# Paged-cache prefetch in the MLA sample attention: two early page groups placed in the idle weight staging buffer, with new slot and semaphore numbering and an earlier key transpose

A Trainium2 kernel in raw Bass, reviewed for correctness before it was run.

## The reference

~~~python
import math
import jax, jax.numpy as jnp
from jax import lax
import numpy as np
D_MODEL = 1024
BATCH = 1
SEQ = 512
DEPTH = 2
DEC_BATCH = 8
DEC_SEQ = 4
PAST_LEN = 4096
PAGE_SIZE = 128
N_A_LAYERS = DEPTH // 2
N_B_LAYERS = DEPTH - N_A_LAYERS
GLA_HEADS = 4
GLA_DK = (D_MODEL // 2) // GLA_HEADS
GLA_DV = D_MODEL // GLA_HEADS
GLA_GATE_RANK = 16
GLA_GATE_TEMP = 16.0
GLA_CHUNK = 64
MLA_HEADS = 8
MLA_NOPE = 128
MLA_ROPE = 64
MLA_V = 128
MLA_Q_RANK = 384
MLA_KV_RANK = 256
ROPE_THETA = 10000.0
Q_BLOCK = 128
FFN_DIM = 2816
CONV_W = 3
EPS = 1e-6
kernel_name = 'yoco_gla_mla_convffn_step'
def rmsnorm(x, g):
    xf = x.astype(jnp.float32)
    y = xf * lax.rsqrt(jnp.mean(xf * xf, axis=-1, keepdims=True) + EPS)
    return (y * g.astype(jnp.float32)).astype(x.dtype)
def rope(x, pos):
    half = x.shape[-1] // 2
    inv = ROPE_THETA ** (-jnp.arange(half, dtype=jnp.float32) / half)
    ang = pos.astype(jnp.float32)[:, None] * inv[None, :]
    ang = ang.reshape((ang.shape[0],) + (1,) * (x.ndim - 3) + (half,))
    cos, sin = jnp.cos(ang), jnp.sin(ang)
    xf = x.astype(jnp.float32)
    x1, x2 = xf[..., :half], xf[..., half:]
    return jnp.concatenate([x1 * cos - x2 * sin, x2 * cos + x1 * sin], axis=-1).astype(x.dtype)
def gla_recurrence(q, k, v, lg, s0):
    B, T, H, _ = q.shape
    C = math.gcd(T, GLA_CHUNK)
    N = T // C
    def to_chunks(a):
        return a.reshape(B, N, C, H, a.shape[-1]).transpose(1, 0, 3, 2, 4).astype(jnp.float32)
    tril = jnp.tril(jnp.ones((C, C), dtype=bool))
    def step(S, inp):
        qc, kc, vc, gc = inp
        b = jnp.cumsum(gc, axis=2)
        b_last = b[:, :, -1:, :]
        qe = qc * jnp.exp(b)
        ke = kc * jnp.exp(-b)
        A = jnp.where(tril, jnp.einsum('bhtk,bhsk->bhts', qe, ke), 0.0)
        o = jnp.einsum('bhts,bhsv->bhtv', A, vc) + jnp.einsum('bhtk,bhkv->bhtv', qe, S)
        S_new = jnp.swapaxes(jnp.exp(b_last), -1, -2) * S + jnp.einsum(
            'bhsk,bhsv->bhkv', kc * jnp.exp(b_last - b), vc)
        return S_new, o
    S, o = lax.scan(step, s0.astype(jnp.float32), (to_chunks(q), to_chunks(k), to_chunks(v), to_chunks(lg)))
    o = o.transpose(1, 0, 3, 2, 4).reshape(B, T, H, v.shape[-1])
    return o.astype(v.dtype), S
def gla_mixer(h, s0, w_q, w_k, w_v, w_gk1, w_gk2, b_gk, w_r, g_norm, w_o):
    B, T, _ = h.shape
    q = (h @ w_q).reshape(B, T, GLA_HEADS, GLA_DK) * (GLA_DK ** -0.5)
    k = (h @ w_k).reshape(B, T, GLA_HEADS, GLA_DK)
    v = (h @ w_v).reshape(B, T, GLA_HEADS, GLA_DV)
    lg = jax.nn.log_sigmoid(((h @ w_gk1) @ w_gk2 + b_gk).astype(jnp.float32)) / GLA_GATE_TEMP
    lg = lg.reshape(B, T, GLA_HEADS, GLA_DK)
    o, s_new = gla_recurrence(q, k, v, lg, s0)
    o = rmsnorm(o, g_norm) * jax.nn.silu((h @ w_r).reshape(B, T, GLA_HEADS, GLA_DV))
    return o.reshape(B, T, GLA_HEADS * GLA_DV) @ w_o, s_new
def mla_attend(q_abs, q_rope, ckv, kr, q_pos, k_pos):
    B, T, H, R = q_abs.shape
    qb = math.gcd(T, Q_BLOCK)
    nb = T // qb
    scale = (MLA_NOPE + MLA_ROPE) ** -0.5
    def blocks(a):
        return jnp.moveaxis(a.reshape((B, nb, qb) + a.shape[2:]), 1, 0)
    def one_block(args):
        qa, qr, qp = args
        s = (jnp.einsum('bqhr,bkr->bhqk', qa, ckv) + jnp.einsum('bqhd,bkd->bhqk', qr, kr)).astype(jnp.float32) * scale
        s = jnp.where((k_pos[None, :] <= qp[:, None])[None, None], s, -jnp.inf)
        pr = jax.nn.softmax(s, axis=-1).astype(ckv.dtype)
        return jnp.einsum('bhqk,bkr->bqhr', pr, ckv)
    o = lax.map(one_block, (blocks(q_abs), blocks(q_rope), q_pos.reshape(nb, qb)))
    return jnp.moveaxis(o, 0, 1).reshape(B, T, H, R)
def mla_mixer(h, q_pos, k_pos, ckv_all, kr_all, w_dq, q_norm, w_uq, w_uk, w_uv, w_o):
    B, T, _ = h.shape
    cq = rmsnorm(h @ w_dq, q_norm)
    q = (cq @ w_uq).reshape(B, T, MLA_HEADS, MLA_NOPE + MLA_ROPE)
    q_nope = q[..., :MLA_NOPE]
    q_rope = rope(q[..., MLA_NOPE:], q_pos)
    q_abs = jnp.einsum('bthn,rhn->bthr', q_nope, w_uk)
    o_lat = mla_attend(q_abs, q_rope, ckv_all, kr_all, q_pos, k_pos)
    o = jnp.einsum('bthr,rhv->bthv', o_lat, w_uv).reshape(B, T, MLA_HEADS * MLA_V)
    return o @ w_o
def conv_ffn(h, buf, w_gate, w_up, conv_w, conv_b, w_down):
    T = h.shape[1]
    u = h @ w_gate
    upad = jnp.concatenate([buf.astype(u.dtype), u], axis=1)
    c = conv_b + sum(conv_w[j] * upad[:, j:j + T] for j in range(CONV_W))
    y = (jax.nn.gelu(c) * (h @ w_up)) @ w_down
    return y, upad[:, -(CONV_W - 1):]
def trunk(x, gla_s0, conv_s0, past_ckv, past_kr, p):
    B, T, _ = x.shape
    n_past = past_ckv.shape[1]
    q_pos = n_past + jnp.arange(T, dtype=jnp.int32)
    k_pos = jnp.arange(n_past + T, dtype=jnp.int32)
    gla_states, conv_bufs = [], []
    ckv_new = kr_new = ckv_all = kr_all = None
    for l in range(DEPTH):
        h = rmsnorm(x, p['norm_mix_pre'][l])
        if l < N_A_LAYERS:
            mix, s_new = gla_mixer(h, gla_s0[l], p['gla_w_q'][l], p['gla_w_k'][l], p['gla_w_v'][l],
                                   p['gla_w_gk1'][l], p['gla_w_gk2'][l], p['gla_b_gk'][l],
                                   p['gla_w_r'][l], p['gla_norm'][l], p['gla_w_o'][l])
            gla_states.append(s_new)
        else:
            if l == N_A_LAYERS:
                hk = rmsnorm(x, p['mla_kv_src_norm'])
                ckv_new = rmsnorm(hk @ p['mla_w_dkv'], p['mla_kv_norm'])
                kr_new = rope(hk @ p['mla_w_kr'], q_pos)
                ckv_all = jnp.concatenate([past_ckv.astype(ckv_new.dtype), ckv_new], axis=1)
                kr_all = jnp.concatenate([past_kr.astype(kr_new.dtype), kr_new], axis=1)
            j = l - N_A_LAYERS
            mix = mla_mixer(h, q_pos, k_pos, ckv_all, kr_all, p['mla_w_dq'][j], p['mla_q_norm'][j],
                            p['mla_w_uq'][j], p['mla_w_uk'], p['mla_w_uv'], p['mla_w_o'][j])
        x = x + rmsnorm(mix, p['norm_mix_post'][l])
        h = rmsnorm(x, p['norm_ffn_pre'][l])
        f, buf = conv_ffn(h, conv_s0[l], p['ffn_w_gate'][l], p['ffn_w_up'][l], p['ffn_conv_w'][l],
                          p['ffn_conv_b'][l], p['ffn_w_down'][l])
        conv_bufs.append(buf)
        x = x + rmsnorm(f, p['norm_ffn_post'][l])
    return x, jnp.stack(gla_states), jnp.stack(conv_bufs), ckv_new, kr_new
def setup_inputs(seed: int = 0) -> dict:
    key = jax.random.key(seed)
    ks = iter(jax.random.split(key, 48))
    f32 = jnp.float32
    def nrm(shape, fan_in):
        return jax.random.normal(next(ks), shape, f32) * (fan_in ** -0.5)
    def gain(shape):
        return 1.0 + 0.05 * jax.random.normal(next(ks), shape, f32)
    n_pages = PAST_LEN // PAGE_SIZE
    n_used = DEC_BATCH * n_pages
    n_pool = n_used + max(1, n_used // 4)
    D, F = D_MODEL, FFN_DIM
    out = {}
    out['x_prompt'] = jax.random.normal(next(ks), (BATCH, SEQ, D), f32)
    out['x_sample'] = jax.random.normal(next(ks), (DEC_BATCH, DEC_SEQ, D), f32)
    out['state_gla'] = 0.5 * jax.random.normal(next(ks), (N_A_LAYERS, DEC_BATCH, GLA_HEADS, GLA_DK, GLA_DV), f32)
    out['state_ffn_conv'] = jax.random.normal(next(ks), (DEPTH, DEC_BATCH, CONV_W - 1, F), f32)
    out['cache_ckv'] = jax.random.normal(next(ks), (n_pool, PAGE_SIZE, MLA_KV_RANK), f32)
    out['cache_krope'] = jax.random.normal(next(ks), (n_pool, PAGE_SIZE, MLA_ROPE), f32)
    out['page_table'] = jax.random.permutation(next(ks), n_pool)[:n_used].reshape(DEC_BATCH, n_pages).astype(jnp.int32)
    out['norm_mix_pre'] = gain((DEPTH, D))
    out['norm_mix_post'] = gain((DEPTH, D))
    out['norm_ffn_pre'] = gain((DEPTH, D))
    out['norm_ffn_post'] = gain((DEPTH, D))
    out['ffn_w_gate'] = nrm((DEPTH, D, F), D)
    out['ffn_w_up'] = nrm((DEPTH, D, F), D)
    out['ffn_conv_w'] = nrm((DEPTH, CONV_W, F), CONV_W)
    out['ffn_conv_b'] = 0.02 * jax.random.normal(next(ks), (DEPTH, F), f32)
    out['ffn_w_down'] = nrm((DEPTH, F, D), F)
    A = N_A_LAYERS
    out['gla_w_q'] = nrm((A, D, GLA_HEADS * GLA_DK), D)
    out['gla_w_k'] = nrm((A, D, GLA_HEADS * GLA_DK), D)
    out['gla_w_v'] = nrm((A, D, GLA_HEADS * GLA_DV), D)
    out['gla_w_gk1'] = nrm((A, D, GLA_GATE_RANK), D)
    out['gla_w_gk2'] = nrm((A, GLA_GATE_RANK, GLA_HEADS * GLA_DK), GLA_GATE_RANK)
    out['gla_b_gk'] = 0.1 * jax.random.normal(next(ks), (A, GLA_HEADS * GLA_DK), f32)
    out['gla_w_r'] = nrm((A, D, GLA_HEADS * GLA_DV), D)
    out['gla_norm'] = gain((A, GLA_DV))
    out['gla_w_o'] = nrm((A, GLA_HEADS * GLA_DV, D), GLA_HEADS * GLA_DV)
    Bn = N_B_LAYERS
    out['mla_kv_src_norm'] = gain((D,))
    out['mla_w_dkv'] = nrm((D, MLA_KV_RANK), D)
    out['mla_kv_norm'] = gain((MLA_KV_RANK,))
    out['mla_w_kr'] = nrm((D, MLA_ROPE), D)
    out['mla_w_uk'] = nrm((MLA_KV_RANK, MLA_HEADS, MLA_NOPE), MLA_KV_RANK)
    out['mla_w_uv'] = nrm((MLA_KV_RANK, MLA_HEADS, MLA_V), MLA_KV_RANK)
    out['mla_w_dq'] = nrm((Bn, D, MLA_Q_RANK), D)
    out['mla_q_norm'] = gain((Bn, MLA_Q_RANK))
    out['mla_w_uq'] = nrm((Bn, MLA_Q_RANK, MLA_HEADS * (MLA_NOPE + MLA_ROPE)), MLA_Q_RANK)
    out['mla_w_o'] = nrm((Bn, MLA_HEADS * MLA_V, D), MLA_HEADS * MLA_V)
    return out
def reference(x_prompt, x_sample, state_gla, state_ffn_conv, cache_ckv, cache_krope, page_table,
              norm_mix_pre, norm_mix_post, norm_ffn_pre, norm_ffn_post,
              ffn_w_gate, ffn_w_up, ffn_conv_w, ffn_conv_b, ffn_w_down,
              gla_w_q, gla_w_k, gla_w_v, gla_w_gk1, gla_w_gk2, gla_b_gk, gla_w_r, gla_norm, gla_w_o,
              mla_kv_src_norm, mla_w_dkv, mla_kv_norm, mla_w_kr, mla_w_uk, mla_w_uv,
              mla_w_dq, mla_q_norm, mla_w_uq, mla_w_o):
    p = dict(norm_mix_pre=norm_mix_pre, norm_mix_post=norm_mix_post, norm_ffn_pre=norm_ffn_pre,
             norm_ffn_post=norm_ffn_post, ffn_w_gate=ffn_w_gate, ffn_w_up=ffn_w_up, ffn_conv_w=ffn_conv_w,
             ffn_conv_b=ffn_conv_b, ffn_w_down=ffn_w_down, gla_w_q=gla_w_q, gla_w_k=gla_w_k, gla_w_v=gla_w_v,
             gla_w_gk1=gla_w_gk1, gla_w_gk2=gla_w_gk2, gla_b_gk=gla_b_gk, gla_w_r=gla_w_r, gla_norm=gla_norm,
             gla_w_o=gla_w_o, mla_kv_src_norm=mla_kv_src_norm, mla_w_dkv=mla_w_dkv, mla_kv_norm=mla_kv_norm,
             mla_w_kr=mla_w_kr, mla_w_uk=mla_w_uk, mla_w_uv=mla_w_uv, mla_w_dq=mla_w_dq, mla_q_norm=mla_q_norm,
             mla_w_uq=mla_w_uq, mla_w_o=mla_w_o)
    bp = x_prompt.shape[0]
    gla0_p = jnp.zeros((N_A_LAYERS, bp, GLA_HEADS, GLA_DK, GLA_DV), jnp.float32)
    conv0_p = jnp.zeros((DEPTH, bp, CONV_W - 1, FFN_DIM), x_prompt.dtype)
    ckv0_p = jnp.zeros((bp, 0, MLA_KV_RANK), x_prompt.dtype)
    kr0_p = jnp.zeros((bp, 0, MLA_ROPE), x_prompt.dtype)
    y_prompt, gla_p, conv_p, ckv_p, kr_p = trunk(x_prompt, gla0_p, conv0_p, ckv0_p, kr0_p, p)
    bd = x_sample.shape[0]
    past_ckv = cache_ckv[page_table].reshape(bd, -1, MLA_KV_RANK)
    past_kr = cache_krope[page_table].reshape(bd, -1, MLA_ROPE)
    y_sample, gla_s, conv_s, ckv_s, kr_s = trunk(x_sample, state_gla, state_ffn_conv, past_ckv, past_kr, p)
    return (y_prompt, y_sample, gla_p, gla_s, conv_p, conv_s, ckv_p, ckv_s, kr_p, kr_s)
_drawn_inputs = setup_inputs
def setup_inputs(seed=0):
    import zlib
    import numpy as np
    out = dict(_drawn_inputs(seed))
    spreads = {}
    factors = {'ffn_conv_b': 3.292}
    for name, (base, spread) in spreads.items():
        noise = np.random.default_rng([zlib.crc32(name.encode()), seed]).standard_normal(out[name].shape)
        drawn = base * np.exp(spread * noise) if base else spread * noise
        out[name] = __import__('jax').numpy.asarray(drawn.astype(out[name].dtype))
    for name, factor in factors.items():
        out[name] = (out[name] * factor).astype(out[name].dtype)
    return out
~~~

## The kernel before

This version passed the check below.

Parts that the change does not touch are left out, as marked.

~~~python
import numpy as np
import concourse.bass as bass
from concourse import mybir
from contextlib import ExitStack
F32 = mybir.dt.float32
F32R = mybir.dt.float32r
U32 = mybir.dt.uint32
I32 = mybir.dt.int32
ALU = mybir.AluOpType
ACT = mybir.ActivationFunctionType
AX = mybir.AxisListType
P = 128
D = 1024
DC = D // P
SEQ, NSEQ, TS = 512, 8, 4
NS = NSEQ * TS
NT = SEQ + NS
HALF = NT // 2
DEPTH = 2
H_G, DK, DV = 4, 128, 256
CH = 64
NCH = SEQ // CH
TILES = SEQ // P
RANK = 16
GATE_TEMP = 16.0
H_M, NOPE, ROPE, VD = 8, 128, 64, 128
QR, KVR = 384, 256
QC, KC = QR // P, KVR // P
FF = 2816
FC = FF // P
PAST, PAGE = 4096, 128
NPG = PAST // PAGE
ROW = KVR + ROPE
EPS = 1e-6
SCALE = (NOPE + ROPE) ** -0.5
NEG = -1e30
SLOT = FC // 2 * P
GROUP = 4 * 4 * ROW
PCOL = {}
# ... lines 40 to 45 left out
NPAR = _n
PLAIN = 4
PAIRS = FC - PLAIN
GATE_UP = 2 * PLAIN + PAIRS
DIRECT = 2
# ... lines 51 to 54 left out
PRODUCTS = 7
# ... lines 56 to 59 left out
def hi_parts(p):
    return p + (PRODUCTS - 1) * pairs_before(p)
def lo_parts(p):
    return p + 2 * pairs_before(p)
SQ_BASE = [0, 8, 16, 24, 32, 40, 42, 45, 53, 61]
SQ_LEN = [8, 8, 8, 8, 8, 2, 3, 8, 8, 8]
class Steps:
    def __init__(self, eng, sem):
        self.eng, self.sem, self.n, self.i, self.per = eng, sem, 0, None, 0
    def up(self):
# ... lines 70 to 73 left out
    def wait(self):
        self.eng.wait_ge(self.sem, self.now())
    def enter(self, i, per):
        self.i, self.per, self.n0 = i, per, self.n
# ... lines 78 to 81 left out
def trunk_program(nc, io):
    ctx = ExitStack()
    with ctx:
        def sem(name):
            return ctx.enter_context(nc.semaphore(name))
# ... lines 87 to 117 left out
        Z = A0 + 34816
        GU = 3 * CH
        GW = TILES * GU + NS
# ... lines 121 to 130 left out
        GT = Z + 80768
# ... lines 132 to 140 left out
        S = at("S", GT + 8192, [P, H_G, DV])
# ... lines 142 to 156 left out
        E = Z + 95744
        US = 2 + SEQ
        UW = US + NSEQ * (2 + TS)
        CW = UW - 2
# ... lines 161 to 208 left out
        pst = at("pst", Z + 105728, [P, 4, 32])
        krz = at("krz", krz_off, [P, 2, SEQ])
        qabs = at("qabs", Z + 39168, [P, KC, NSEQ, 32])
        qrz = at("qrz", Z + 49536 + GROUP, [P, 2, NSEQ, 32])
        ckn = at("ckn", Z + 42240, [P, KVR])
        fl = at("fl", Z + 43264, [P, 8, NSEQ])
        hl = at("hl", Z + 32256, [P, 4, 2 * NSEQ])
        flt = at("flt", Z + 43520, [NSEQ, 2, P])
        olat = at("olat", Z + 44544, [P, KC, H_M, NS])
        page_ids = at("page_ids", Z + 44544, [1, NSEQ * NPG], I32)
        nm = at("nm", Z + 46592, [P, NS])
        kr_t = at("kr_t", Z + 25600, [P, 2, SEQ])
        p_t = at("p_t", Z + 29696, [P, 5, P])
        pg_off = [Z + GROUP * k for k in range(5)] + [Z + 49536] + [Z + 67584 + GROUP * k for k in range(8)]
        pg_off = [pg_off[5]] + pg_off[:5] + pg_off[7:10] + [pg_off[6]] + pg_off[10:]
        pages = [at(f"pages{k}", o, [P, 4 * ROW]) for k, o in enumerate(pg_off)]
        k_t = at("k_t", hi_off, [P, 4, KC, SEQ])
        ps = at("ps", Z + 32512, [P, SEQ + NS])
        ob = at("ob", scr_off, [P, NSEQ, KVR])
        assert base + top[0] <= nc.sbuf_usable_end, (base + top[0], nc.sbuf_usable_end)
        lin = ctx.enter_context(nc.psum_tensor("lin", [P, 4, 512], F32))
        px = ctx.enter_context(nc.psum_tensor("px", [P, 4, 512], F32))
        banks = [lin[:, k, :] for k in range(4)] + [px[:, k, :] for k in range(4)]
        def col(name, k=0, n=1):
            return par[:, PCOL[name] + k:PCOL[name] + k + n]
        raw_ready = [sem("raw_ready0"), sem("raw_ready1")]
        w_hi, w_lo = sem("w_hi"), sem("w_lo")
        w_used = sem("w_used")
        evac = sem("evac")
        tile_done = sem("tile_done")
        x_in = [sem(f"x_in{k}") for k in range(4)]
# ... lines 240 to 272 left out
        OPS = 1 + PRODUCTS + FC
        US_ALL = 3 * PLAIN + 5 * PAIRS
# ... lines 275 to 277 left out
        def count(i, base_, per, j):
            return base_ + per * j if i is None else i * (2 * per) + (base_ + per * j)
        by_sample = lambda ap, width: ap.rearrange("p (b t) -> p b t", t=width)
        c_ps = px[:, 0:2, 0:CW // 2]
        two = lambda ap: ap.rearrange("p (a b) -> p a b", a=2)
        u_pads = by_sample(u[:, US:UW], 2 + TS)[:, :, 0:2]
        u_new = by_sample(u[:, US:UW], 2 + TS)[:, :, 2:2 + TS]
        gl_new = by_sample(gl[:, US:UW], 2 + TS)[:, :, 0:TS]
        mla_in, ck_norm, ckh_done, ckl_done, cqh_done, cql_done, rot_ps, rot_done = (sem(n) for n in (
            "mla_in", "ck_norm", "ckh_done", "ckl_done", "cqh_done", "cql_done", "rot_ps", "rot_done"))
        qa_ps, qa_out, qa_done, qr_done, ckn_ps, ckn_done = (sem(n) for n in ("qa_ps", "qa_out", "qa_done", "qr_done", "ckn_ps", "ckn_done"))
        sc_ps, mx_done, pe_done, pn_done, pt_ps, pt_done, pv_ps, mh_done, ml_done = (sem(n) for n in (
            "sc_ps", "mx_done", "pe_done", "pn_done", "pt_ps", "pt_done", "pv_ps", "mh_done", "ml_done"))
        kz_done = sem("kz_done")
        zero_done = sem("zero_done")
        pg_ready = [sem(f"pg_ready{k}") for k in range(len(pages))]
        pg_odd = [sem(f"pg_odd{k}") for k in range(len(pages))]
        t_ps, ta_done, tv_done, tr_done, qk_ps, sm_done, ex_done, scale_done, pts_ps, pts_done, ptn_done, pvg_ps, o_done = (
            sem(n) for n in ("t_ps", "ta_done", "tv_done", "tr_done", "qk_ps", "sm_done", "ex_done", "scale_done", "pts_ps",
                             "pts_done", "ptn_done", "pvg_ps", "o_done"))
        fin_ps, fin_v, fin_a, fin_h, fin_l = (sem(n) for n in ("fin_ps", "fin_v", "fin_a", "fin_h", "fin_l"))
        NU = TILES * H_G
        def unit(n):
            i, h = divmod(n, H_G)
            return i, h, slice(i * P, (i + 1) * P)
        def gla_slot(u):
            return 7 * u // 2
        R0 = P_G2 - DC
        LAG_O = 5
        UNIT_AT = {gla_slot(u): u for u in range(NU)}
        SK_AT = {14 * h + 3: h for h in range(H_G)}
        SQ_AT = {14 * h + 4: h for h in range(H_G)}
        SO_AT = {14 * h + 7: h for h in range(H_G)}
        SD_AT = {14 * h + 9 + 2 * g: (h, g) for h in range(H_G) for g in range(NSEQ // 2)}
        LAST_TURN, SAMPLE_SUM = 56, 51
        SILU_AT, GATE_AT = {54: (0, 1, 2), 55: (3, 4, 5), 57: (6,)}, {55: (0, 1), 56: (2, 3), 57: (4, 5), 58: (6,)}
        GATE_STEPS = 11
# ... lines 315 to 327 left out
            tile_signal[t] = (w_used, used(P_M1 + t - T_M1 + 1 - DIRECT))
        n_mid = 2 * DIRECT
        for t0, t1, p0, per in ((T_UQ, T_UK, P_UQ, 3), (T_UK, T_M3, P_UK, 4)):
            for t in range(t0, t1):
                if (t - t0) % per == per - 1:
                    tile_signal[t] = (w_used, used(p0 + (t - t0) // per + 1))
                else:
                    n_mid += 1
                    tile_signal[t] = (tile_done, n_mid)
        for t in range(T_M3, T_END):
            tile_signal[t] = (w_used, used(P_M3 + t - T_M3 + 1) if t < T_F1A else used(P_F1A + t - T_F1A + 1 - DIRECT) if t < T_F1B
                              else used(P_F1B + 2 * (t - T_F1B) + 2))
        for e, t0 in enumerate((T_F0A, T_M1, T_F1A)):
            for m in range(DIRECT):
                tile_signal[t0 + m] = (tile_done, DIRECT * e + m + 1 if e < 2 else n_mid + m + 1)
        def latent(g, j, lo=0, hi=KVR):
            start = j * ROW + (ROPE if j % 2 else 0)
            return pages[g % len(pages)][:, start + lo:start + hi]
        def rotary_keys(g, pair):
            return pages[g % len(pages)][:, 2 * pair * ROW + KVR:2 * pair * ROW + KVR + 2 * ROPE]
        UNITS = 2 * NSEQ
        k_bank = lambda g, r: banks[2 * (g % 2) + r]
        r_bank, s_bank, p_bank = banks[4], banks[5], banks[6]
        new_scores = lambda u: (banks[0] if u == UNITS - 1 else banks[7])[:, 0:NS]
        new_probs, o_part = banks[7][0:NS, P:2 * P], banks[7][:, 2 * P:4 * P]
        def load_pages(eng, which, ready):
            eng.wait_ge(mla_in, 16 * 10)
            eng.wait_ge(qa_ps, 1)
            for g in range(4 * UNITS):
                k = g % len(pages)
                if g == 1:
                    eng.wait_ge(sc_ps, H_M * TILES)
                    eng.wait_ge(qr_done, 4)
                elif g == 9:
                    eng.wait_ge(ml_done, H_M)
                    eng.wait_ge(pt_done, TILES * H_M)
                elif g >= len(pages):
                    eng.wait_ge(pvg_ps, g - len(pages) + 1)
                for j in which:
                    page = eng.value_load(page_ids[0:1, 4 * g + j:4 * g + j + 1], min_val=0, max_val=io["n_pool"] - 1)
                    cols = slice(0, ROW) if j % 2 else slice(ROPE, ROPE + ROW)
                    eng.dma_start(pages[k][:, j * ROW:(j + 1) * ROW], io["cache"][page, :, cols]).then_inc(ready[k], 16)
        def turned(g, part):
            return 5 * (g // 2) + 2 * (g % 2) + part
        def with_new(u):
            return u + 1 + (u + 1) // 2
        BY_PAIR = (2, 4, 8)
        FIRST_ORDER = (0, 1, 2, 5, 3, 6, 7, 4)
        SECOND_ORDER = (0, 5, 1, 6, 2, 7, 3, 4)
        POOL_1ST, POOL_2ND = DC - 3, DC - 3
        LAG = DC
        def sums_before(n):
            return sum(4 if k in BY_PAIR else 1 for k in range(n))
        def first_halves(n):
            return sum(k for m, k in ((1, 2), (3, 1), (7, 2), (9, 1)) if m < n)
        sc_bank = (banks[1], banks[7], banks[0], banks[2])
        def causal_keys(qb):
            return (qb + 1) * P
        HALVED = (1, 3, 7, 9)
        AHEAD = {1: 4, 3: 4, 7: 4}
# ... lines 388 to 395 left out
        EARLY = 4
        LAG_D = FC // 2
        last_t = sum(AHEAD.values())
        SECOND_STEP = {0: 0, 1: 1, 5: 2, 2: 3, 6: 4, 3: 5, 7: 6, 4: 7}
# ... lines 400 to 408 left out
        def _(sp_):
            def load_panel(p, src):
                slot = p % 2
                if p >= 2:
                    sp_.wait_ge(w_lo, lo_parts(p - 1))
                sp_.dma_start(w_raw[:, slot, 0:src.shape[-1]], src).then_inc(raw_ready[slot], 16)
            def load_run(src, p0, s0, count):
# ... lines 416 to 418 left out
                with sp_.Fori(0, count // 2) as i:
                    for k in range(2):
                        sp_.wait_ge(w_lo, i * 2 + lo_parts(p0 + k - 1))
                        sp_.dma_start(w_raw[:, (p0 + k) % 2, 0:src.shape[-1]],
                                      src[i * 2 + (s0 + k)]).then_inc(raw_ready[(p0 + k) % 2], 16)
# ... lines 424 to 470 left out
            def ffn_loads(layer, pa, sa, pb, event, n_stat):
# ... lines 472 to 488 left out
                for j in range(2, PAIRS):
                    sp_.wait_ge(w_sum, 4 * (PAIRS * layer + j - 1))
                    sp_.wait_ge(w_lo, lo_parts(ps_ + j - 1))
                    load_pair(j)
                sp_.wait_ge(w_sum, 4 * (PAIRS * (layer + 1) - 1))
                sp_.wait_ge(w_lo, lo_parts(pb - 1))
                sp_.dma_start(flat(wq_raw[0][:])[:, 0:SLOT], io["w11"][16 * layer]).then_inc(raw_ready[pb % 2], 16)
                sp_.wait_ge(w_used, used(pb - 1) + 4)
                sp_.wait_ge(w_lo, lo_parts(pb))
                sp_.dma_start(w_raw[:, (pb + 1) % 2, :], io["w11"][16 * layer + 2]).then_inc(raw_ready[(pb + 1) % 2], 16)
                load_panel(pb + 2, io["w11"][16 * layer + 1])
# ... lines 500 to 507 left out
            load_panel(P_M1, io["w8"][s8 + 2])
            load_panel(P_M1 + 1, io["w8"][s8 + 3])
            sp_.wait_ge(cb_out, 16)
            sp_.wait_ge(w_used, used(P_M1))
            for dst, src in ((swap[:], io["consts"][:, 256:384]), (causal[:], io["consts"][:, 552:680]),
                             (newmask[:].rearrange("p a b -> p (a b)"), io["consts"][:, 680:936]),
                             (gsum[:], io["consts"][:, 936:1064]), (sel[:], io["consts"][:, 1064:1096]),
                             (cos[:], io["cos"]), (sin[:], io["sin"])):
                sp_.dma_start(dst, src).then_inc(mla_in, 16)
            sp_.dma_start(wukt[:], io["w_ukt"]).then_inc(mla_in, 16)
            sp_.dma_start(wuvr[:], io["w_uv"]).then_inc(mla_in, 16)
            sp_.wait_ge(w_used, used(P_M1 + 1))
            for k in range(2, 4):
                load_panel(P_M1 + k, io["w8"][s8 + 2 + k])
            load_run(io["w9"], P_UQ, 0, 4)
            sp_.wait_ge(ck_norm, KC)
            sp_.dma_start(io["ckv"], ckf[:]).then_inc(y_out, 16)
            sp_.wait_ge(rot_done, 3)
            sp_.dma_start(io["krope"], krf[0:ROPE, :]).then_inc(y_out, 16)
            load_run(io["w8"], P_UK, s8 + 6, 4)
            load_panel(P_M3, io["w8"][s8 + 10])
            load_panel(P_M3 + 1, io["w8"][s8 + 11])
            sp_.wait_ge(w_used, used(P_M3))
            sp_.dma_start(page_ids[:], io["page_table"]).then_inc(mla_in, 16)
            load_pages(sp_, (0, 2), pg_ready)
            load_run(io["w8"], P_M3 + 2, s8 + 12, 6)
            load_direct(7, s8 + 18, P_M3 + 4)
            ffn_loads(1, P_F1A - DIRECT, s8 + 18, P_F1B, 2, 8)
            sp_.wait_ge(us_done, 2 * US_ALL)
            sp_.dma_start(io["conv_out"][1], cb[:]).then_inc(cb_out, 16)
            for c_ in FIRST_ORDER:
                if c_ < POOL_1ST:
                    sp_.wait_ge(h_x, last_t + c_ + 1)
                else:
                    sp_.wait_ge(xv_done, c_ - POOL_1ST + 1)
                sp_.dma_start(io["y_t"][:, c_, first], x[:, c_, first]).then_inc(y_out, 16)
            for c_ in SECOND_ORDER:
                if c_ < POOL_2ND:
                    sp_.wait_ge(x_done, 3 * DC + c_ + 1)
                else:
                    sp_.wait_ge(xv_done, DC - POOL_1ST + c_ - POOL_2ND + 1)
# ... lines 549 to 552 left out
        def _(pool):
            g = nc.gpsimd
            def split_lo(p):
# ... lines 556 to 558 left out
                n = P * chunks_of(p)
                g.tensor_tensor(w_l[:, p % 2, 0:n], raw_panel(p)[:, 0:n], w_h[:, p % 2, 0:n].bitcast(F32), ALU.subtract).then_inc(w_lo, 1)
            def split_lo_at(i, step_, p, chunks):
                pool.wait_ge(w_hi, i * step_ + hi_parts(p + 1))
                n = P * chunks
                g.tensor_tensor(w_l[:, p % 2, 0:n], w_raw[:, p % 2, 0:n], w_h[:, p % 2, 0:n].bitcast(F32), ALU.subtract).then_inc(w_lo, 1)
            def ffn(layer, pa, ta):
                f0, us0, ps_ = layer * FC, layer * US_ALL, pa + 2 * PLAIN
# ... lines 567 to 572 left out
                def quarter_lo(i, j, n, which, nth):
                    pool.wait_ge(w_hi, count(i, hi_parts(ps_) + nth, PRODUCTS, j))
                    g.tensor_tensor(wq_l[n], quarter(j, which), wq_h[n].bitcast(F32), ALU.subtract).then_inc(w_lo, 1)
                for f in range(PLAIN):
                    if layer or f:
# ... lines 578 to 589 left out
                quarter_lo(None, 0, 3, A22, 4)
                def pair(i, j, last=False):
                    us1 = us0 + 3 * PLAIN
                    if i is None and j == 0:
# ... lines 594 to 617 left out
            def ffn_down(pb):
# ... lines 619 to 622 left out
                split_lo(pb + 17)
            pool.wait_ge(w_lo, 1)
            split_lo(1)
            split_lo(2)
            with pool.Fori(0, (P_G2 - 3) // 2) as i:
                for k in range(2):
                    split_lo_at(i, 2, k + 3, 8)
            pool.wait_ge(w_lo, P_G2 + 2)
            for p in range(P_G2 + 2, P_F0A + 1):
                split_lo(p)
            ffn(0, P_F0A - DIRECT, T_F0A)
            ffn_down(P_F0B)
            for p in range(P_M1 + 2, P_M3):
                split_lo(p)
                if p == P_UK:
# ... lines 638 to 640 left out
                    pool.wait_ge(rot_done, 3)
                    pool.wait_ge(w_lo, lo_parts(P_UK + 1))
                    for half in range(2):
                        own, other = slice(ROPE * half, ROPE * half + ROPE), slice(ROPE * (1 - half), ROPE * (1 - half) + ROPE)
# ... lines 645 to 649 left out
                    for half in range(2):
                        g.memset(qrz[ROPE * (1 - half):ROPE * (1 - half) + ROPE, half], 0.0).then_inc(kz_done, 1)
                        pool.wait_ge(kz_done, 5 + half)
            load_pages(pool, (1, 3), pg_odd)
# ... lines 654 to 664 left out
        def _(act):
            fn = nc.scalar.activation
            def split_hi(p, cols=None):
                if p >= P_END:
                    return
# ... lines 670 to 700 left out
            def last_squares(n, t, gain, also=None):
# ... lines 702 to 715 left out
                s_, done = tile_signal[t]
                act.wait_ge(s_, done)
                fn(sq[:, i % 2, second], lin[:, 2 * (t % 2) + 1, 0:HALF], ACT.Square).then_inc(sq_done, 1)
                act.wait_ge(sq_used, i + 1)
# ... lines 720 to 722 left out
            def last_two_squares(n, t, gain):
# ... lines 724 to 732 left out
                for m in range(2):
                    s_, done = tile_signal[t + m]
                    act.wait_ge(s_, done)
                    fn(sq[:, (i - 1 + m) % 2, second], lin[:, 2 * ((t + m) % 2) + 1, 0:HALF], ACT.Square).then_inc(sq_done, 1)
                    for ch in range(AHEAD[n]) if m == 0 else ():
# ... lines 738 to 879 left out
            def ffn(layer, pa, ta, pb, tb_, n_stat):
# ... lines 881 to 896 left out
                def quarter_hi(i, j, n, free=True):
# ... lines 898 to 908 left out
                    elif n in (2, 3):
                        act.wait_ge(w_lo, lo_parts(ps_ - 1 if n == 2 else ps_))
                    elif n > 4:
                        act.wait_ge(w_used, used(ps_))
# ... lines 913 to 947 left out
                def operand_hi(k):
# ... lines 949 to 954 left out
                    if k > 16:
                        act.wait_ge(w_lo, lo_parts(pb + 1))
                    fn(a_hs[k][:], a[:, k, :], ACT.Copy).then_inc(op_h, 1)
                gain = PCOL["ffn_pre"] + layer * DC
# ... lines 959 to 983 left out
                quarter_hi(None, 0, 4)
                def pair(i, j):
                    part(i, j, 0)
                    quarter_hi(i, j, 6)
# ... lines 988 to 1079 left out
            for p in range(P_UQ + 2, P_M3):
                split_hi(p)
                if p == P_UK + 1:
                    act.wait_ge(qa_ps, 1)
                    fn(flat(tb[:])[:, 0:2 * KVR], px[:, 0, :], ACT.Copy).then_inc(qa_out, 1)
            act.wait_ge(ckn_ps, 1)
            act.wait_ge(w_used, used(P_M3))
            act.wait_ge(zero_done, 1)
            fn(ckn[0:NS, :], px[0:NS, 1, 0:KVR], ACT.Copy).then_inc(ckn_done, 1)
            NM = H_M * TILES
            tr_bank = (banks[3], banks[4])
            pv_bank = (banks[5], banks[6])
            act.wait_ge(evac, T_M3)
            def probs(n):
# ... lines 1094 to 1098 left out
                fn(pr[:, n % 2, 0:keys], sc_bank[n % 4][:, 0:keys], ACT.Exp, scale=SCALE, bias=pst[:, 1, n:n + 1],
                   accum_out=pst[:, 2, n:n + 1]).then_inc(pe_done, 1)
            def probs_turned(n):
                h, qb = divmod(n, TILES)
# ... lines 1103 to 1105 left out
                fn(pt[:, 0:qb + 1, qb * P:(qb + 1) * P],
                   tr_bank[n % 2][:, 0:(qb + 1) * P].rearrange("p (k t) -> p k t", t=P), ACT.Copy).then_inc(pt_done, 1)
            def head_hi(h):
                act.wait_ge(pv_ps, h + 1)
# ... lines 1110 to 1124 left out
            def pages_turned(g):
                act.wait_ge(t_ps, turned(g, 1))
                if g == 0:
                    act.wait_ge(w_used, used(P_M3))
                elif g % 4 == 0:
                    act.wait_ge(qk_ps, g // 4)
# ... lines 1131 to 1145 left out
            def page_probs_turned(u):
                act.wait_ge(pts_ps, with_new(u) - u % 2)
                if u:
                    act.wait_ge(pvg_ps, 4 * u)
                fn(p_t[:, 0:4, :], p_bank.rearrange("p (k t) -> p k t", k=4), ACT.Copy).then_inc(pts_done, 1)
            for unit_ in range(UNITS):
# ... lines 1152 to 1166 left out
            act.wait_ge(fin_ps, NSEQ + 4)
            fn(ps[:, 0:2 * KVR], banks[4][:], ACT.Copy).then_inc(fin_a, 1)
            act.wait_ge(fin_ps, NSEQ + 6)
            fn(ps[:, 0:2 * VD], banks[6][:, 0:2 * VD], ACT.Copy).then_inc(fin_a, 1)
# ... lines 1171 to 1176 left out
        def _(dve):
# ... lines 1178 to 1181 left out
            def complete(t):
                s_, n = tile_signal[t]
                dve.wait_ge(s_, n)
            def leave(t, out, scale=None):
                complete(t)
# ... lines 1187 to 1204 left out
            def panel_lo(p):
                dve.wait_ge(w_hi, p + 1)
                if p:
                    dve.wait_ge(w_lo, p)
                v.tensor_tensor(w_l[:, p % 2, 0:D], w_raw[:, p % 2, 0:D], w_h[:, p % 2, 0:D].bitcast(F32), ALU.subtract).then_inc(w_lo, 1)
            panel_lo(0)
            for chs, sqs in (((0, 1), (0,)), ((2, 3), (1,)), ((4, 5), ()), ((6, 7), range(2, DC - 1))):
# ... lines 1212 to 1409 left out
            def next_input(event, n, t_last, y, y_gain, i0):
# ... lines 1411 to 1415 left out
                for ch in range(DC):
# ... lines 1417 to 1419 left out
                    if ch % 2:
                        i, m = i0 + ch, ch // 2
                        dve.wait_ge(sq_done, i + 1)
                        dve.wait_ge(stat_ps, sums_before(n + 1) + max(m - 1, 0))
                        v.tensor_tensor(pair_sum[m % 2], sq[:, (i - 1) % 2, :], sq[:, i % 2, :], ALU.add).then_inc(sq_used, 2)
            def ffn(layer, pa, ta, pb, tb_, n_stat):
# ... lines 1426 to 1607 left out
                input_lo(3)
                def pair(i, j):
                    conv(i, j - 1)
                    sum_lo(i, j, 6)
# ... lines 1612 to 1742 left out
            NM = H_M * TILES
            pv_bank = (banks[5], banks[6])
            def maxima(n):
# ... lines 1746 to 1748 left out
                dve.wait_ge(sc_ps, n + 1)
                v.tensor_tensor(s_[:, keys - P:keys], s_[:, keys - P:keys], causal[:], ALU.add).then_inc(v_step, step.up())
                step.wait()
                v.reduce_max(pst[:, 0, n:n + 1], s_[:, 0:keys], AX.X).then_inc(v_step, step.up())
                step.wait()
                v.tensor_scalar(pst[:, 1, n:n + 1], pst[:, 0, n:n + 1], -SCALE, None, ALU.mult).then_inc(mx_done, 1)
            def norm_probs(n):
                keys = causal_keys(n % TILES)
                dve.wait_ge(pe_done, n + 1)
                v.reciprocal(pst[:, 3, n:n + 1], pst[:, 2, n:n + 1]).then_inc(v_step, step.up())
                step.wait()
# ... lines 1760 to 1763 left out
            def sample_queries():
                dve.wait_ge(w_used, used(P_M3))
                dve.wait_ge(qa_ps, 2)
                dve.wait_ge(rot_done, 15)
# ... lines 1768 to 1770 left out
                for to in range(2):
                    for odd in range(2):
                        v.tensor_copy(qrz[ROPE * to:ROPE * to + ROPE, to].rearrange("p b (j e t) -> p j e b t", j=4, t=TS)[:, :, odd],
                                      q[ROPE * odd:ROPE * odd + ROPE, 8:12, SEQ:NT].rearrange("p j (b t) -> p j b t", t=TS)).then_inc(qr_done, 1)
            maxima(0)
            maxima(1)
# ... lines 1777 to 1785 left out
            def pages_turned(g):
                dve.wait_ge(t_ps, turned(g, 2))
                if g == 0:
                    dve.wait_ge(w_used, used(P_M3))
                elif g % 4 == 0:
                    dve.wait_ge(qk_ps, g // 4)
                v.tensor_copy(k_t[:, :, 1, (g % 4) * P:(g % 4 + 1) * P], k_bank(g, 1).rearrange("p (j t) -> p j t", j=4)).then_inc(tv_done, 1)
            def page_maxima(u):
# ... lines 1794 to 1806 left out
                step.wait()
                v.tensor_scalar(fl[:, 2, b:b + 1], fl[:, 0, b:b + 1], fl[:, 1, b:b + 1], hl[:, 0, u - 1:u], ALU.max, ALU.max).then_inc(v_step, step.up())
                step.wait()
                v.tensor_scalar(hl[:, 1, u:u + 1], fl[:, 2, b:b + 1], -SCALE, None, ALU.mult).then_inc(sm_done, 1)
# ... lines 1811 to 1817 left out
            def page_outputs(u):
                b = u // 2
                if u % 2 == 0:
                    dve.wait_ge(pvg_ps, 4 * u + 4)
                    v.tensor_copy(ob[:, b, :], o_part).then_inc(o_done, 1)
                    return
# ... lines 1824 to 1895 left out
        def _(pe):
            mm = nc.tensor.matmul
            def take_panel(p):
                pe.wait_ge(w_lo, lo_parts(p + 1))
            def free_set(t):
                if not isinstance(t, int) or t >= 2:
# ... lines 1902 to 1947 left out
            def last_down_tile(p, t, n, low, high):
# ... lines 1949 to 1956 left out
                ones_matmuls(flat(ssq[:]), True, False).then_inc(stat_ps, 1)
                part(p + 1, high[-1:], len(high) - 1, 0, False, True).then_inc(h_tile, 1)
                part(p, low[EARLY:EARLY + 2], EARLY, 1, False, False)
                pe.wait_ge(h_sq, first_halves(n) + 1)
# ... lines 1961 to 2187 left out
            def ffn(layer, pa, ta, pb, tb_, n_stat):
# ... lines 2189 to 2198 left out
                def product(i, j, n, out, start, stop):
                    if n in (0, 3, 5):
                        pe.wait_ge(w_lo, count(i, lo_parts(ps_) + {0: 1, 3: 2, 5: 3}[n], 3, j))
                    else:
                        pe.wait_ge(ws_lo, count(i, 4 * PAIRS * layer + {1: 1, 2: 2, 4: 3, 6: 4}[n], 4, j))
# ... lines 2204 to 2209 left out
                    last.then_inc(w_used, 1)
                def pair(i, j):
                    peeled = i is None and j == 0
                    out = bank_a[j % 2]
# ... lines 2214 to 2259 left out
                def whole_tile(i, m):
                    for k in range(2):
                        pe.wait_ge(w_lo, lo_parts(pb + 2 * m + k + 1) if i is None else i * 4 + lo_parts(pb + 2 * m + k + 1))
                        if k == 0:
                            pe.wait_ge(evac, tb_ + m - 1 if i is None else i * 2 + (tb_ + m - 1))
# ... lines 2265 to 2363 left out
            NM = H_M * TILES
# ... lines 2365 to 2368 left out
            def scores(n):
                h, qb = divmod(n, TILES)
                keys = causal_keys(qb)
                if n >= 4:
                    pe.wait_ge(pe_done, n - 3)
                mm(sc_bank[n % 4][:, 0:keys], q[:, h, qb * P:(qb + 1) * P], kn[:, h, 0:keys], start=True, stop=False)
                mm(sc_bank[n % 4][:, 0:keys], q[:, 8 + h // 2, qb * P:(qb + 1) * P], krz[:, h % 2, 0:keys],
                   start=False, stop=True).then_inc(sc_ps, 1)
            def turn_probs(n):
                h, qb = divmod(n, TILES)
                pe.wait_ge(pn_done, n + 1)
                if n >= 2:
                    pe.wait_ge(pt_done, n - 1)
                for kt in range(qb + 1):
                    last = nc.tensor.transpose(tr_bank[n % 2][:, kt * P:(kt + 1) * P], pr[:, n % 2, kt * P:(kt + 1) * P], ident[:])
                last.then_inc(pt_ps, 1)
            def values(h):
                pe.wait_ge(pt_done, TILES * (h + 1))
                if h >= 2:
                    pe.wait_ge(ml_done, h - 1)
                for kt in range(TILES):
                    last = mm(pv_bank[h % 2][:, kt * P:SEQ], vm[:, kt, h * VD:(h + 1) * VD], pt[:, kt, kt * P:SEQ],
                              start=kt == 0, stop=kt == TILES - 1, skip_group_check=True)
                last.then_inc(pv_ps, 1)
            def turn_group(g):
                for ready in (pg_ready, pg_odd):
                    pe.wait_ge(ready[g % len(pages)], 32 * (g // len(pages) + 1))
                for r in range(KC):
                    if g >= 2:
                        pe.wait_ge(ta_done if r == 0 else tv_done, g - 1)
                    for j in range(4):
                        last = nc.tensor.transpose(k_bank(g, r)[:, j * P:(j + 1) * P], latent(g, j, r * P, (r + 1) * P), ident[:])
                    last.then_inc(t_ps, 1)
                if g % 2 == 0:
                    return
                if g > 1:
                    pe.wait_ge(tr_done, g // 2)
                for e in range(2):
                    for j in range(2):
                        last = nc.tensor.transpose(r_bank[:, (2 * e + j) * P:(2 * e + j + 1) * P], rotary_keys(g - 1 + e, j), ident[:])
                last.then_inc(t_ps, 1)
            pe.wait_ge(kz_done, 6)
            scores(0)
            scores(1)
            pe.wait_ge(evac, T_M3)
            scores(2)
            pe.wait_ge(qa_done, KC)
            pe.wait_ge(ckn_done, 1)
            for n in range(NM):
                if n + 3 < NM:
                    scores(n + 3)
                if n == NM - 1:
                    pe.wait_ge(pe_done, NM - 1)
                    turn_group(0)
                turn_probs(n)
                if n % TILES == 0 and n:
                    values(n // TILES - 1)
            values(H_M - 1)
            pe.wait_ge(pe_done, NM)
            pe.wait_ge(pt_done, NM)
            def score_unit(u):
                b = u // 2
                for r, sem_ in ((0, ta_done), (1, tv_done)):
                    pe.wait_ge(sem_, 4 * u + 4)
                    for j in range(4):
                        mm(s_bank[32 * j:32 * j + 32, :], qabs[:, r, b, :], k_t[:, j, r, :], start=r == 0, stop=False,
                           tile_position=(0, 32 * j))
                pe.wait_ge(tr_done, 2 * u + 2)
                for j in range(4):
                    last = mm(s_bank[32 * j:32 * j + 32, :], qrz[:, j % 2, b, :], kr_t[:, j // 2, :],
                              start=False, stop=True, tile_position=(0, 32 * j))
                if u % 2 == 0:
                    last.then_inc(qk_ps, 1)
                    return
                if u < UNITS - 1:
                    pe.wait_ge(o_done, u)
# ... lines 2445 to 2460 left out
            def page_values(u):
                pe.wait_ge(pts_done, u + 1)
                if u:
                    pe.wait_ge(o_done, u)
                if u % 2:
                    pe.wait_ge(ptn_done, u // 2 + 1)
                for kk in range(4):
                    for j in range(4):
                        last = mm(o_part[32 * j:32 * j + 32, :], p_t[:, kk, 32 * j:32 * j + 32], latent(4 * u + kk, j),
                                  start=kk == 0, stop=kk == 3 and u % 2 == 0, tile_position=(0, 32 * j))
                    last.then_inc(pvg_ps, 1)
                if u % 2:
                    for j in range(4):
                        last = mm(o_part[32 * j:32 * j + 32, :], p_t[:, 4, 32 * j:32 * j + 32], ckn[:],
                                  start=False, stop=True, tile_position=(0, 32 * j))
                    last.then_inc(fin_ps, 1)
            for unit_ in range(UNITS):
                for kk in range(3):
                    if unit_ or kk:
                        turn_group(4 * unit_ + kk)
                if unit_:
                    turn_page_probs(unit_ - 1)
                turn_group(4 * unit_ + 3)
                if 0 < unit_ < UNITS - 1:
                    page_values(unit_ - 1)
                elif unit_ == 0:
                    pe.wait_ge(ml_done, H_M)
                    pe.wait_ge(qr_done, 4)
                score_unit(unit_)
            page_values(UNITS - 2)
            turn_page_probs(UNITS - 1)
            page_values(UNITS - 1)
            def first_half(p, t, chunks):
                tile_matmuls(p % 2, t % 2, xg_h, xg_l, chunks, w0=chunks[0], start=chunks[0] == 0, stop=chunks[-1] == DC - 1,
                             halves_=(0,))
            nc.tensor.transpose(banks[3][0:NSEQ, 0:P], fl[:, 2, :], ident[:]).then_inc(fin_ps, 1)
            take_panel(P_M3)
            first_half(P_M3, T_M3, range(0, 4))
            pe.wait_ge(fin_v, 2)
            nc.tensor.transpose(banks[1][:, 0:NSEQ], flt[:, 1, :], ident[0:NSEQ, 0:NSEQ]).then_inc(fin_ps, 1)
            first_half(P_M3, T_M3, range(4, 6))
            pe.wait_ge(fin_v, 5)
            mm(banks[3][:, 0:NSEQ], gsum[:], fl[:, 0, :], start=True, stop=True).then_inc(fin_ps, 1)
# ... lines 2504 to 2534 left out
            for k in range(2):
                tile_matmuls((P_M3 + k) % 2, (T_M3 + k) % 2, xg_h, xg_l, range(DC), halves_=(1,)).then_inc(w_used, 1)
            for k in range(2, DC - 2):
                panel(P_M3 + k, T_M3 + k, xg_h, xg_l)
            last_two_tiles(P_F1A - 2, T_F1A - 2, 7)
            ffn(1, P_F1A - DIRECT, T_F1A, P_F1B, T_F1B, 8)
_OUTS = [("y_t", (P, DC, NT)), ("gla_p", (P, H_G, DV)), ("gla_s", (H_G, P, NSEQ, DV)),
# ... lines 2542 to 2548 left out
def laid_out(inp):
# ... lines 2550 to 2618 left out
    out["cos"] = np.ascontiguousarray(np.tile(np.cos(ang).astype(f32).T, (4, 1)))
    out["sin"] = np.ascontiguousarray(np.tile(np.sin(ang).astype(f32).T, (4, 1)))
# ... lines 2621 to 2630 left out
def kernel(**inputs):
# ... lines 2632 to 2636 left out
    for name, arr in arrays.items():
        io[name] = nc.dram_tensor(name, arr.shape, mybir.dt.from_np(arr.dtype), kind="ExternalInput").ap()
    for name, shape in _OUTS:
        io[name] = nc.dram_tensor(name, shape, F32, kind="ExternalOutput").ap()
# ... lines 2641 to 2655 left out
~~~

## The change

The change starts the paged latent-cache loads sooner. Page groups 1 and 2 go into the raw weight buffer, which is idle during attention once the panels before `P_M3` have been split, so they need not wait for the prompt scores to finish. The later groups move two places along the fourteen-slot ring, and groups 1 and 2 borrow the semaphores of the last two slots. Panels `P_M3` and `P_M3 + 1` are loaded after the pages, and group 1's latents are transposed before the last head's value product, with the rotary transpose split into its own step.

~~~diff
--- before.py
+++ after.py
@@ -220,8 +220,10 @@
         kr_t = at("kr_t", Z + 25600, [P, 2, SEQ])
         p_t = at("p_t", Z + 29696, [P, 5, P])
         pg_off = [Z + GROUP * k for k in range(5)] + [Z + 49536] + [Z + 67584 + GROUP * k for k in range(8)]
         pg_off = [pg_off[5]] + pg_off[:5] + pg_off[7:10] + [pg_off[6]] + pg_off[10:]
+        PG = len(pg_off)
+        pg_off += [raw_off, raw_off + GROUP]
         pages = [at(f"pages{k}", o, [P, 4 * ROW]) for k, o in enumerate(pg_off)]
         k_t = at("k_t", hi_off, [P, 4, KC, SEQ])
         ps = at("ps", Z + 32512, [P, SEQ + NS])
         ob = at("ob", scr_off, [P, NSEQ, KVR])
@@ -289,10 +291,10 @@
         sc_ps, mx_done, pe_done, pn_done, pt_ps, pt_done, pv_ps, mh_done, ml_done = (sem(n) for n in (
             "sc_ps", "mx_done", "pe_done", "pn_done", "pt_ps", "pt_done", "pv_ps", "mh_done", "ml_done"))
         kz_done = sem("kz_done")
         zero_done = sem("zero_done")
-        pg_ready = [sem(f"pg_ready{k}") for k in range(len(pages))]
-        pg_odd = [sem(f"pg_odd{k}") for k in range(len(pages))]
+        pg_ready = [sem(f"pg_ready{k}") for k in range(PG)]
+        pg_odd = [sem(f"pg_odd{k}") for k in range(PG)]
         t_ps, ta_done, tv_done, tr_done, qk_ps, sm_done, ex_done, scale_done, pts_ps, pts_done, ptn_done, pvg_ps, o_done = (
             sem(n) for n in ("t_ps", "ta_done", "tv_done", "tr_done", "qk_ps", "sm_done", "ex_done", "scale_done", "pts_ps",
                              "pts_done", "ptn_done", "pvg_ps", "o_done"))
         fin_ps, fin_v, fin_a, fin_h, fin_l = (sem(n) for n in ("fin_ps", "fin_v", "fin_a", "fin_h", "fin_l"))
@@ -339,13 +341,18 @@
                               else used(P_F1B + 2 * (t - T_F1B) + 2))
         for e, t0 in enumerate((T_F0A, T_M1, T_F1A)):
             for m in range(DIRECT):
                 tile_signal[t0 + m] = (tile_done, DIRECT * e + m + 1 if e < 2 else n_mid + m + 1)
+        def page_slot(g):
+            return PG + g - 1 if g in (1, 2) else max(g - 2, 0) % PG
+        def page_signal(g):
+            k = PG - 3 + g if g in (1, 2) else page_slot(g)
+            return k, 32 * (max(g - 2, 0) // PG + 1 + (g > 2 and k >= PG - 2))
         def latent(g, j, lo=0, hi=KVR):
             start = j * ROW + (ROPE if j % 2 else 0)
-            return pages[g % len(pages)][:, start + lo:start + hi]
+            return pages[page_slot(g)][:, start + lo:start + hi]
         def rotary_keys(g, pair):
-            return pages[g % len(pages)][:, 2 * pair * ROW + KVR:2 * pair * ROW + KVR + 2 * ROPE]
+            return pages[page_slot(g)][:, 2 * pair * ROW + KVR:2 * pair * ROW + KVR + 2 * ROPE]
         UNITS = 2 * NSEQ
         k_bank = lambda g, r: banks[2 * (g % 2) + r]
         r_bank, s_bank, p_bank = banks[4], banks[5], banks[6]
         new_scores = lambda u: (banks[0] if u == UNITS - 1 else banks[7])[:, 0:NS]
@@ -353,21 +360,25 @@
         def load_pages(eng, which, ready):
             eng.wait_ge(mla_in, 16 * 10)
             eng.wait_ge(qa_ps, 1)
             for g in range(4 * UNITS):
-                k = g % len(pages)
+                k, s_ = page_slot(g), page_signal(g)[0]
                 if g == 1:
+                    eng.wait_ge(w_lo, lo_parts(P_M3))
+                elif g == 3:
                     eng.wait_ge(sc_ps, H_M * TILES)
                     eng.wait_ge(qr_done, 4)
-                elif g == 9:
+                elif g == 11:
                     eng.wait_ge(ml_done, H_M)
                     eng.wait_ge(pt_done, TILES * H_M)
-                elif g >= len(pages):
-                    eng.wait_ge(pvg_ps, g - len(pages) + 1)
+                elif PG <= g < PG + 2:
+                    eng.wait_ge(ready[s_], 32)
+                elif g >= PG + 2:
+                    eng.wait_ge(pvg_ps, g - PG + 1)
                 for j in which:
                     page = eng.value_load(page_ids[0:1, 4 * g + j:4 * g + j + 1], min_val=0, max_val=io["n_pool"] - 1)
                     cols = slice(0, ROW) if j % 2 else slice(ROPE, ROPE + ROW)
-                    eng.dma_start(pages[k][:, j * ROW:(j + 1) * ROW], io["cache"][page, :, cols]).then_inc(ready[k], 16)
+                    eng.dma_start(pages[k][:, j * ROW:(j + 1) * ROW], io["cache"][page, :, cols]).then_inc(ready[s_], 16)
         def turned(g, part):
             return 5 * (g // 2) + 2 * (g % 2) + part
         def with_new(u):
             return u + 1 + (u + 1) // 2
@@ -524,13 +535,14 @@
             sp_.dma_start(io["ckv"], ckf[:]).then_inc(y_out, 16)
             sp_.wait_ge(rot_done, 3)
             sp_.dma_start(io["krope"], krf[0:ROPE, :]).then_inc(y_out, 16)
             load_run(io["w8"], P_UK, s8 + 6, 4)
-            load_panel(P_M3, io["w8"][s8 + 10])
-            load_panel(P_M3 + 1, io["w8"][s8 + 11])
             sp_.wait_ge(w_used, used(P_M3))
             sp_.dma_start(page_ids[:], io["page_table"]).then_inc(mla_in, 16)
             load_pages(sp_, (0, 2), pg_ready)
+            sp_.wait_ge(pvg_ps, 3)
+            load_panel(P_M3, io["w8"][s8 + 10])
+            load_panel(P_M3 + 1, io["w8"][s8 + 11])
             load_run(io["w8"], P_M3 + 2, s8 + 12, 6)
             load_direct(7, s8 + 18, P_M3 + 4)
             ffn_loads(1, P_F1A - DIRECT, s8 + 18, P_F1B, 2, 8)
             sp_.wait_ge(us_done, 2 * US_ALL)
@@ -2391,17 +2403,16 @@
                               start=kt == 0, stop=kt == TILES - 1, skip_group_check=True)
                 last.then_inc(pv_ps, 1)
             def turn_group(g):
                 for ready in (pg_ready, pg_odd):
-                    pe.wait_ge(ready[g % len(pages)], 32 * (g // len(pages) + 1))
+                    pe.wait_ge(ready[page_signal(g)[0]], page_signal(g)[1])
                 for r in range(KC):
                     if g >= 2:
                         pe.wait_ge(ta_done if r == 0 else tv_done, g - 1)
                     for j in range(4):
                         last = nc.tensor.transpose(k_bank(g, r)[:, j * P:(j + 1) * P], latent(g, j, r * P, (r + 1) * P), ident[:])
                     last.then_inc(t_ps, 1)
-                if g % 2 == 0:
-                    return
+            def turn_rotary(g):
                 if g > 1:
                     pe.wait_ge(tr_done, g // 2)
                 for e in range(2):
                     for j in range(2):
@@ -2422,11 +2433,14 @@
                     turn_group(0)
                 turn_probs(n)
                 if n % TILES == 0 and n:
                     values(n // TILES - 1)
+            pe.wait_ge(pe_done, NM)
+            pe.wait_ge(pt_done, NM - 1)
+            turn_group(1)
             values(H_M - 1)
-            pe.wait_ge(pe_done, NM)
             pe.wait_ge(pt_done, NM)
+            turn_rotary(1)
             def score_unit(u):
                 b = u // 2
                 for r, sem_ in ((0, ta_done), (1, tv_done)):
                     pe.wait_ge(sem_, 4 * u + 4)
@@ -2475,13 +2489,16 @@
                                   start=False, stop=True, tile_position=(0, 32 * j))
                     last.then_inc(fin_ps, 1)
             for unit_ in range(UNITS):
                 for kk in range(3):
-                    if unit_ or kk:
+                    if unit_ or kk == 2:
                         turn_group(4 * unit_ + kk)
+                        if kk == 1:
+                            turn_rotary(4 * unit_ + 1)
                 if unit_:
                     turn_page_probs(unit_ - 1)
                 turn_group(4 * unit_ + 3)
+                turn_rotary(4 * unit_ + 3)
                 if 0 < unit_ < UNITS - 1:
                     page_values(unit_ - 1)
                 elif unit_ == 0:
                     pe.wait_ge(ml_done, H_M)
~~~

## The check

The check is the build for the chip, then a run in the instruction-level simulator with its race detector on. The run must end, and the outputs must be finite and agree with the reference within bounds. The ways it can end:

A. it passes
B. a data race: two accesses to the same memory (SBUF, PSUM or DRAM) that nothing orders, a PSUM bank conflict among them
C. a semaphore race: a wait that different increments can meet, or an increment or clear that is not ordered with a wait and can change what the wait sees
D. deadlock or hang: instructions wait on each other for ever, whether the build finds the cycle, the simulator stops, or the run times out
E. NaN or inf turns up in an output or on the way
F. wrong values: finite, but they differ from the reference by more than the check allows
G. a read of memory that was never written or still holds another tile's data, or an access out of bounds
H. the build refuses the kernel: no space, an operand or instruction that the hardware rules do not allow, or a check of the builder such as low-precision accumulation
I. the chip stops the program with an error

## The review, before the run

**Raw buffer reuse (the riskiest place).** `GROUP` is 5120 bytes and a raw slot is 1408 × 4 = 5632 bytes. The two new pages cover 10240 of 11264 bytes, assuming the elided `w_raw` is `[P, 2, SLOT]` at `raw_off`.
- Before the writes, `eng.wait_ge(w_lo, lo_parts(P_M3))` means every panel below `P_M3` has been split. Each low split waits for `w_hi`, so the ACT reads are covered too.
- After the writes, only PE reads these pages. Its last reads are in `page_values(0)`, which raises `pvg_ps` to 3 at group 2. SP waits for `pvg_ps` of 3 before `load_panel(P_M3, ...)`, and group 63 has already made it wait for 50.
- Pool's odd-page writes reach SP through `pg_odd`, then PE, then `pvg_ps`.
- Panels used to sit here during attention, so no live tensor overlaps their columns. The tail of each raw slot, beyond a panel, is the part that cannot be seen.

**Slot numbering.** PG is 14. Groups 1 and 2 take slots 14 and 15. Group 0 takes slot 0, and every later group takes (g−2) mod 14.
- Groups 3 to 10 land in slots 1 to 8 behind the `sc_ps`/`qr_done` wait. Group 11 lands in slot 9 behind `ml_done`/`pt_done`. These are the old gates, moved by two along with the slots.
- From group 16 the previous occupant is g−14, and the wait is `pvg_ps` ≥ g−13. Slot 0 at group 16 last held group 0, so its wait of 3 is stricter than needed.

**Semaphore counts.** Each group adds 32 to `pg_ready` and 32 to `pg_odd`.
- Signal 12 carries groups 1, 14, 28, 42, 56. `page_signal` gives 32, 64, 96, 128, 160.
- Signal 13 carries groups 2, 15, 29, 43, 57 with the same values.
- Slot 0 carries 0, 16, 30, 44, 58; slot 1 carries 3, 17, 31, 45, 59. Both end at 160.
- Group 15 may be issued before PE waits for group 2. `eng.wait_ge(ready[s_], 32)` orders group 2's increments before group 15's, so a wait for 32 can be met only by group 2. Group 14 has the same guard.

**Early `turn_group(1)`.** It writes banks 2 and 3.
- Bank 2 is `sc_bank[3]`, last holding scores 31; `pe_done` of 32 frees it, and DVE's maxima precede that through `mx_done`.
- Bank 3 is `tr_bank[0]`, last used for n = 30; `pt_done` of 31 frees it.
- Bank 4 held n = 31. `turn_rotary(1)` writes it only after `pt_done` of 32.
- `values(7)` accumulates in bank 6, so no open group is touched.
- The resulting copies write `k_t`, over weight halves already released by `w_used`. The rotary step stays behind `values(7)`, so the `kr_t` writes keep their old order.

**Transpose counts.** Group 0 gives `t_ps` 1–2, group 1 gives 3–4, and rotary 1 gives 5. Groups 2 and 3 give 6–9 and rotary 3 gives 10. This matches `turned`. In unit 0 only kk = 2 runs in the loop; later units call `turn_rotary` after kk = 1 and after group 4u+3, as before.

**Deadlock.** Group 1 depends on `w_lo`, the page table and `qa_ps`, none of which needs `values(7)`. Group 4u+3 needs `pvg_ps` ≥ 4u−10, while page values through unit u−2 already give 4u−4. The `P_M3` loads wait only until `pvg_ps` reaches 50, during unit 13. Their high halves cannot be split earlier anyway, because `k_t` occupies that memory until the last scores.

**Other checks.**
- `page_ids` is now written without a direct wait on the last `w_lo`. `w_used` of `used(P_M3)` implies it, since PE waits on `w_lo` before using a panel.
- `mla_in` still totals 160.
- `latent` and `rotary_keys` both use `page_slot`, so the arithmetic is unchanged.

The least trust belongs to the tails of the raw buffer: a small constant aliased there in elided code would be overwritten.

A 83%, B 6%, C 4%, D 3%, E 0.5%, F 2%, G 0.5%, H 1%, I 0%

Forecast: A

## The result

The version passed the check. It also gave the right result on a Trainium2 chip.

## Which parts matter

Each of these was run through the same check:

- the change without its part at lines 369 to 529 (from `eng.dma_start(pages[k][:, j * ROW:(j + 1) * ROW], io["cache"][page, :,`) of the kernel before: was refused by the build ("IndexError: list index out of range /   line 2660, in kernel: trunk_program(nc, io) /   line 419, in trunk_program: @block.sync")

## Why

**The borrowed memory.** Groups 1 and 2 are placed at `raw_off` and `raw_off + GROUP`. With `GROUP` at 5120 bytes and a raw slot at `SLOT` × 4 = 5632 bytes, group 1 lies in the first slot. Group 2 starts in that slot's tail and runs through most of the second. Both slots must therefore be idle, which `eng.wait_ge(w_lo, lo_parts(P_M3))` ensures on each issuing queue: all panels below `P_M3` have had their low part taken. It may not be the only cover: the `page_ids` load follows `sp_.wait_ge(w_used, used(P_M3))`, and both queues wait for that load through `mla_in`, so a smaller count here need not race (not run).

**Giving it back.** The moved loads of panels `P_M3` and `P_M3 + 1` overwrite bytes of the pages. Their last reader is `page_values(0)`, which raises `pvg_ps` once per group. Count 3 therefore covers group 2, and `sp_.wait_ge(pvg_ps, 3)` asks for that. Group 63 has already made SP wait for 63 − 14 + 1 = 50, so the explicit line is not what binds. Leaving the two loads ahead of the pages would have put panel data and page data in the same bytes (not run).

**Slots against signals.** There are sixteen page tensors and fourteen semaphores per issuing queue. `page_slot` gives groups 1 and 2 slots 14 and 15, while `page_signal` gives them semaphores 12 and 13. The run with a part left out decides this point: `ready[k]` came back, k reached 14, and the build stopped with "IndexError: list index out of range". That run stopped before simulation, so it says nothing about taking the two panel loads from their old place, which is in the same part.

**Shared semaphores.** Signal 12 serves groups 1, 14, 28, 42 and 56, and PE expects 32, 64, 96, 128 and 160. The term `(g > 2 and k >= PG - 2)` supplies the extra 32. Without it, PE would take group 14 as ready at 32, a count that group 1 alone meets. Group 15, on signal 13, has a fresh slot and needs no `pvg_ps` wait, so `eng.wait_ge(ready[s_], 32)` is what keeps its increments from mixing with group 2's. The Trainium skill, "DMA: Bandwidth & Descriptors", states that two transfers in flight on one semaphore can satisfy a wait before the first has fully landed. From group 16 on, `pvg_ps` orders each reuse.

**The earlier transpose.** `turn_group(1)` writes banks 2 and 3.
- Bank 2 last held scores 31, and `pe_done` of `NM` shows the exponential has read them.
- Bank 3 last held the turned probabilities of n = 30, and `pt_done` of `NM - 1` shows they are copied.
- Bank 4 held those of n = 31, so `turn_rotary(1)` waits for `pt_done` of `NM`.

Putting both parts together behind `NM - 1` could have overwritten bank 4 before its copy was done (not run). The order of `t_ps` increments is unchanged: 1–2 for group 0, 3–4 for group 1, 5 for its rotary part. The waits built on `turned` therefore still name the right event.

**No cycle.** In code order `turn_group(1)` precedes `values(H_M - 1)`. The pages of group 1 need the splits, the page table and `qa_ps`, all earlier. Its other waits, `pe_done` of `NM` and `pt_done` of `NM - 1`, come before the `pt_done` of `NM` that `values(H_M - 1)` itself needs. So nothing it waits for depends on that value product.

**Not settled.** The declaration of `w_raw` is left out above, so the fit of the pages into it is inferred from `SLOT`, `GROUP` and the pass. No run removed a single wait, so which of them are strictly needed is read from the code.

## On a chip

This version also gave the right result on a Trainium2 chip. DMA completion times can vary between runs, so one right run does not prove the ordering by itself. That rests on the waits in the code and on the simulator's race detector.

## The review in hindsight

The forecast was right. Two steps decided it. One was working out the signal values group by group and finding that `eng.wait_ge(ready[s_], 32)` keeps group 15 apart from group 2. The other was tying the last read of the borrowed buffer to `pvg_ps` before the panel loads. The bank-by-bank check of the early transpose, with 31 for bank 3 and 32 for bank 4, closed the PSUM risk.

One argument holds for the panels' columns alone, as the review's next sentence says: "Panels used to sit here during attention, so no live tensor overlaps their columns." Eight-chunk panels of 1024 columns fill only 4096 of 5632 bytes per slot, and the pages also cover the first slot's tail and 512 bytes of the second's. The review did mark the tails as the place of least trust, and the pass found no harm there.

It did not spell out that a slot number can no longer index the semaphore lists, which is the slip the run with a part left out exposed, though its signal numbers use the right mapping.

## What to carry to other kernels

When a ring gains slots but not semaphores, list for each trip the slot, the signal and the expected count, and check that every index fits its own list. When two transfers that are waited for separately share a semaphore, check that the second is not started before the first has completed; the Trainium skill's DMA page says why a count reached part-way proves nothing. When a buffer is lent to another use, find the last reader on each side of the loan and the wait that names it.
